# A change to a kernel

A Trainium2 kernel in raw Bass. Each change is traced through the code before it is run; then its result is given, and at the end why.

## The inputs

From the reference program:

~~~python
D_MODEL = 1024
BATCH = 1
SEQ = 512
DEPTH = 2
N_HEADS = 16
HEAD_DIM = 64
A_HEADS = 8
B_HEADS = 8
MOBA_BLOCK = 256
MOBA_TOPK = 3
MOBA_Q_CHUNK = 64
IDX_HEADS = 16
IDX_DIM = 64
DSA_TOPK_MAX = 256
DSA_Q_CHUNK = 128
DILATED_PATTERNS = ((128, 1), (512, 4), (2048, 16))
REL_BUCKETS = 32
REL_MAX_DIST = 128
D_FF = 2816
CONV_WIDTH = 3
RMS_EPS = 1e-6
DEPTH_2 = 1
CTX_LEN = 256
GRID_W = 64
BRANCH_WIDTH = 512
N_BRANCH = 3
A_KV_HEADS = 2
WINDOW = 128
B_KV_HEADS = 2
C_HEADS = 4
C_DK = 128
C_DV = 128
CHUNK = 64
BLOCK = 128
CONV_W = 3
ROPE_THETA = 10000.0
AXIS_ROPE_DIM = HEAD_DIM // 2
N_MOD = 6
EPS = 1e-6
NEG_BIG = -1e30
PROJ_SIZES = (A_HEADS * HEAD_DIM, A_KV_HEADS * HEAD_DIM, A_KV_HEADS * HEAD_DIM,
              B_HEADS * HEAD_DIM, B_KV_HEADS * HEAD_DIM, B_KV_HEADS * HEAD_DIM,
              C_HEADS * C_DK, C_HEADS * C_DK, C_HEADS * C_DK, C_HEADS * C_DV, C_HEADS * C_DV,
              N_BRANCH * D_MODEL)
PROJ_WIDTH = sum(PROJ_SIZES)
def setup_inputs(seed=0):
    out = dict(first_inputs(seed))
    for name, value in second_inputs(seed + 1).items():
        if name != "x":
            out[name + "_2"] = value
    return out
def setup_inputs(seed=0):
    import zlib
    import numpy as np
    out = dict(_drawn_inputs(seed))
    spreads = {}
    factors = {'idx_k_norm': 4.696,
     'attn_norm': 2.96,
     'final_norm': 2.809,
     'ctx_2': 4.4,
     'b_mod_2': 2.826,
     'norm_mix_2': 7.284,
     'norm_ffn_2': 9.971,
     'sink_a_2': 8.0,
     'qn_b_2': 8.0,
     'kn_b_2': 8.0,
     'gn_c_2': 8.0,
     'b_dw_2': 23.633}
    for name, (base, spread) in spreads.items():
        noise = np.random.default_rng([zlib.crc32(name.encode()), seed]).standard_normal(out[name].shape)
        drawn = base * np.exp(spread * noise) if base else spread * noise
        out[name] = jnp.asarray(drawn.astype(out[name].dtype))
    for name, factor in factors.items():
        out[name] = (out[name] * factor).astype(out[name].dtype)
    return out
~~~

## The kernel

This version passes the check below. Parts that the changes do not touch are left out, as marked.

~~~python
import math
from contextlib import ExitStack
import numpy as np
import concourse.bass as bass
from concourse import mybir
F = mybir.dt.float32
R = mybir.dt.float32r
U8 = mybir.dt.uint8
ALU = mybir.AluOpType
ACT = mybir.ActivationFunctionType
AX = mybir.AxisListType
S = 512
D = 1024
# ... lines 14 to 16 left out
CTX = 256
EPS = 1e-6
BIG = 1e30
LOW = -3e38
KEEP = 128
TOEP = 640
LEVELS = (64, 32, 16, 8, 4, 2, 1)
N_SLOT = HALF * 128
SM = {}
# ... lines 26 to 32 left out
CN = {}
# ... lines 34 to 73 left out
    def __init__(self, sem):
        self.sem, self.n, self.value, self.counting = sem, 0, {}, True
    def up(self, step, by=1):
        self.n += by
        self.value[step] = self.n
        return self.sem, by
    def at(self, step):
        return self.sem, 0 if self.counting else self.value[step]
# ... lines 82 to 88 left out
    def __init__(self, do):
        self.do, self.seen = do, {}
    def wait_ge(self, sem, value):
        if self.seen.get(id(sem), 0) < value:
            self.do.wait_ge(sem, value)
            self.seen[id(sem)] = value
def build(nc, t, out):
    ctx = ExitStack()
    with ctx:
        build_in(nc, t, out, ctx)
def build_in(nc, t, out, ctx):
    signals = []
    def signal(name):
        signals.append(Signal(ctx.enter_context(nc.semaphore(name))))
        return signals[-1]
# ... lines 104 to 106 left out
    top = [base0]
    def sb(name, shape, dt=F, at=None):
        n = int(np.prod(shape[1:])) * (1 if dt == U8 else 4)
        n = (n + 63) // 64 * 64
        if at is None:
            off = top[0]
            top[0] += n
        else:
# ... lines 115 to 122 stand in the diff
        return x.rearrange("p (i d) -> p i d", i=n)
    def in_blocks(x):
        return x.rearrange("p (i n) -> p i n", n=128)
# ... lines 126 to 139 left out
    sc1 = sb("sc1", [128, 64])
# ... lines 141 to 144 left out
    mn = sb("mn", [128, 16, 4])
    den = sb("den", [128, 16, 4])
# ... lines 147 to 151 left out
    top[0] = mark1
    tm = [sb(f"tm{i}", [128, S]) for i in range(4)]
    Sp = sb("Sp", [128, 2, S])
    Pr = sb("Pr", [128, 2, 2, S])
    PT = sb("PT", [128, 2, 4, S])
# ... lines 157 to 160 left out
    kT = sb("kT", [128, 3, S])
# ... lines 162 to 167 left out
    rl, wit = Pr, Sp[:, 0, :]
    top[0] = mark1
# ... lines 170 to 178 left out
    top[0] = mark1
    hcH = sb("hcH", [128, KD, CTX], R)
    hcL = sb("hcL", [128, KD, CTX], R)
    mixed2 = sb("mixed2", [128, 8, S])
# ... lines 183 to 213 stand in the diff
    qa = [in_blocks(sq[i][:, :]) for i in range(2)]
# ... lines 215 to 219 left out
    top[0] = mark3
# ... lines 221 to 223 left out
    top[0] = mark1
    mH, mL = sb("mH", [128, KD, S], R), sb("mL", [128, KD, S], R)
    def state(d, c):
        n_ = 4 * d + c
# ... lines 228 to 231 left out
        lo, hi = CN[name]
        return cn[:, lo + a:(hi if b is None else lo + b)]
    def M(name, a=0, b=None):
        lo, hi = SM[name]
        return sm[:, lo + a:(hi if b is None else lo + b)]
    ident = C("ident")
# ... lines 238 to 241 left out
    d_ctx, d_rope, d_band, d_dec, d_lm, d_out = (signal(f"d_{x}") for x in ("ctx", "rope", "band", "dec", "lm", "out"))
    w_hi, w_lo, gemm = signal("w_hi"), signal("w_lo"), signal("gemm")
    ev_a, ev_v = signal("ev_a"), signal("ev_v")
    eps_s, x_s, sq_s, ss_v, ss_p, tot = (signal(x) for x in ("eps_s", "x_s", "sq_s", "ss_v", "ss_p", "tot"))
    rs_ln, rs_s, hf_s, hh_s, hs_s, hl_v, hl_p = (
        signal(x) for x in ("rs_ln", "rs_s", "hf_s", "hh_s", "hs_s", "hl_v", "hl_p"))
    tab, tab_v = signal("tab"), signal("tab_v")
    ik_sq, ik_mm, ik_ln, ik_rs, ik_k, ik_t, ik_w = (
        signal(x) for x in ("ik_sq", "ik_mm", "ik_ln", "ik_rs", "ik_k", "ik_t", "ik_w"))
    sc_mm, sc_rl, sc_acc, tk_s = signal("sc_mm"), signal("sc_rl"), signal("sc_acc"), signal("tk_s")
    vt_mm, vt_c = signal("vt_mm"), signal("vt_c")
    at_s, at_bz, at_i, at_m, at_x, at_r, at_p, at_t, at_c, at_pv, at_fh, at_low = (
        signal("at_" + x) for x in ("s", "bz", "i", "m", "x", "r", "p", "t", "c", "pv", "fh", "low"))
    cv_a, cv_v, sg_a, sg_p, gh_s, gl_s = (signal(x) for x in ("cv_a", "cv_v", "sg_a", "sg_p", "gh_s", "gl_s"))
    sg2, sgv = signal("sg2"), signal("sgv")
    d_c, mo_c, mo_v = several("d_c", 2), signal("mo_c"), signal("mo_v")
    bl, rr_mm, rr_v, rr_a = signal("bl"), signal("rr_mm"), signal("rr_v"), signal("rr_a")
    rp_mm, rp_u, rp_c, rp_d = (signal(x) for x in ("rp_mm", "rp_u", "rp_c", "rp_d"))
    hn_s, hn_mm, hn_ln, hn_rs, hn_x = (signal(x) for x in ("hn_s", "hn_mm", "hn_ln", "hn_rs", "hn_x"))
    t6_mm, t6_c = signal("t6_mm"), signal("t6_c")
# ... lines 262 to 268 left out
        signal(x) for x in ("y_h", "y_lv", "y_lp", "m_g", "m_v", "m_p", "m_h", "m_l", "fin_s"))
    units = weight_units()
    at = {u: n for n, u in enumerate(units)}
# ... lines 272 to 281 left out
    def sp_raw(sp, n):
        if n < len(units):
            if n >= NR:
                sp.wait_ge(*low_at(n - NR))
            sp.do.dma_start(flat_of(rawb, n), t[units[n][0]][units[n][1]]).then_inc(*d_raw[n % NR].up(n, 16))
# ... lines 287 to 292 left out
    def ve_low(ve, n):
        if n < len(units):
            ve.wait_ge(*w_hi.at(n))
            ve.do.tensor_tensor(flat_of(wLb, n), flat_of(rawb, n), flat_of(wHb, n).bitcast(F),
                                ALU.subtract).then_inc(*w_lo.up(n))
# ... lines 298 to 311 left out
        for _ in pe_steps(pe, n, parts, size(n)[0]):
# ... lines 313 to 349 left out
    def ve_norm(ve, z, n, src, gain, scale, dH, dL, ready, shift=None):
# ... lines 351 to 365 left out
    def ac_norm(ac, z, n, dH, shift=None):
# ... lines 367 to 438 left out
        def __init__(self, layer, u, name, index, kind, c, half=0):
            self.layer, self.u, self.n, self.kind, self.c, self.half = layer, u, at[name, index], kind, c, half
            self.name, self.index = name, index
            self.bank = bank[2 + u % 2]
            self.ticks = KTS[name]
# ... lines 444 to 477 left out
    def follow(a, ticks, steps, index=None, keep=None):
# ... lines 479 to 623 left out
    def pe_index(pe, n):
        i, c, W = index_item(n)
# ... lines 626 to 633 left out
        for u in range(2):
            r0 = 64 * u
            ins = pe.do.matmul(bank[4 + 2 * (n % 2) + u][:, :W], qi(c)[r0:r0 + 64, i * 128:i * 128 + 128],
                               kiT[r0:r0 + 64, :W], start=True, stop=True)
        ins.then_inc(*sc_mm.up(n))
    def ac_index(ac, n):
        W = index_item(n)[2]
# ... lines 641 to 647 stand in the diff
        ve.wait_ge(*sc_rl.at(n))
        ve.wait_ge(*ik_w.at(0))
        for u in range(2):
            h = 2 * c + u
            w_ = wiR[:, i, h:h + 1]
# ... lines 653 to 663 left out
    def ve_keep(ve):
        for i in range(1, 4):
            ve.wait_ge(*tk_s.at((i, "c")))
            for r_ in range(KEEP // 8):
# ... lines 668 to 672 left out
                yield
# ... lines 674 to 865 stand in the diff
        def end_of(self, s):
# ... lines 867 to 869 left out
    def pe_pairs(pe, a):
        for s in range(35):
            if s < 32:
                p, i = s // 4, s % 4
                W = 128 * (i + 1)
# ... lines 875 to 908 left out
    def ac_pairs(ac, a):
        for s in range(35):
            if s < 32:
# ... lines 912 to 915 left out
                for u in range(2):
                    h = 2 * p + u
                    ac.wait_ge(*at_m.at((a.key, s, u)))
                    ac.do.activation(Pr[:, s % 2, u, :W], Sp[:, u, :W], ACT.Exp, scale=-1.0, bias=mn[:, h:h + 1, i],
                                     accum_out=den[:, h:h + 1, i]).then_inc(*at_x.up((a.key, s, u)))
            yield
            if (p := a.end_of(s - 2)) is not None:
                ac.wait_ge(*at_pv.at((a.key, p)))
                ac.do.activation(in_blocks(mixH[:, p, :]), turned(bank[6 + p % 2]), ACT.Copy).then_inc(*at_fh.up((a.key, p)))
            if 1 <= s <= 32:
                q = s - 1
                i = q % 4
                ac.wait_ge(*at_t.at((a.key, q)))
# ... lines 929 to 935 stand in the diff
        for s in range(35):
            if (p := a.end_of(s - 3)) is not None:
                ve.wait_ge(*at_fh.at((a.key, p)))
                ve.do.tensor_tensor(in_blocks(mixL[:, p, :]), turned(bank[6 + p % 2]), in_blocks(mixH[:, p, :]).bitcast(F),
                                    ALU.subtract).then_inc(*at_low.up((a.key, p)))
            if s < 32:
                p, i = s // 4, s % 4
                W = 128 * (i + 1)
# ... lines 944 to 990 left out
        def bias(h, i, s, u):
            if is_masked(a, s):
                ve.wait_ge(*at_bz.at((a.key, s, u)))
                return sq[u][:, :128 * (i + 1)]
            ve.wait_ge(*d_tm[h % 4].at((a.key, h)))
            return tm[h % 4][:, 384 - 128 * i:512]
        return bias
    def po_masked(po, a):
        steps = [s for s in range(32) if is_masked(a, s)]
# ... lines 1000 to 1040 left out
        first = 24 * layer + 12 * half
# ... lines 1042 to 1060 left out
        src = bass.AP(t["cvec"].tensor, r_ * D, [[0, 128], [1, D]])
# ... lines 1062 to 1083 left out
        up, down, z = f"up{layer}", f"dn{layer}", normed[layer]
# ... lines 1085 to 1115 left out
    def ac_ffn(ac, layer, shift=None):
        up, down, z = f"up{layer}", f"dn{layer}", normed[layer]
# ... lines 1118 to 1168 left out
    def ve_ffn(ve, layer, gain, shift=None, scale=None):
        up, down, z = f"up{layer}", f"dn{layer}", normed[layer]
# ... lines 1171 to 1215 left out
        up, down, z = f"up{layer}", f"dn{layer}", normed[layer]
# ... lines 1217 to 1231 left out
        up, down = f"up{layer}", f"dn{layer}"
# ... lines 1233 to 1282 left out
        out_, jobs = [], []
# ... lines 1284 to 1333 left out
    def pe_block2(pe):
# ... lines 1335 to 1339 left out
        for x in order2:
# ... lines 1341 to 1355 left out
            elif x[1] == "v" and x[4] == 1:
                g = x[2]
                pe.wait_ge(*ev_a.at((unit2("v", g, 0), "ctx")))
# ... lines 1359 to 1365 stand in the diff
                key = rope_key(*x[1:4])
# ... lines 1367 to 1369 left out
                if x[2] == 0:
                    pe.wait_ge(*ev_a.at(unit2(*x[1:4])))
# ... lines 1372 to 1385 left out
    def pe_turn6(pe, key, src, b0, b1):
        for c in range(6):
            ins = pe.do.transpose(b128((b0, b1)[c // 3], c % 3), src[:, c * 128:c * 128 + 128], ident)
        ins.then_inc(*t6_mm.up(key))
# ... lines 1390 to 1393 left out
    def ac_block2(ac):
# ... lines 1395 to 1407 left out
        for x in order2:
            if x[0] == "ctx":
                ac_scale(ac, "ctx", CTX)
                ac_norm(ac, "ctx", CTX, tiles(hcH), shift_c)
            elif x[0] == "unit":
                ac_high(ac, unit2(*x[1:4]) + 3)
            elif x[4] == 0:
                kind, g, c = x[1:4]
# ... lines 1416 to 1423 stand in the diff
                if (u := users.index((kind, g, c))):
                    ac.wait_ge(*rp_mm.at(rope_key(*users[u - 1])))
                    ac.wait_ge(*rp_c.at(rope_key(*users[u - 1])))
                ac.do.activation(qtmp[i], bank[b], ACT.Copy,
                                 scale=(-0.125, 1.0)[g] if kind == "q" else 1.0).then_inc(*ev_a.up(n))
# ... lines 1429 to 1448 left out
    def rotated(lane):
        lane.wait_ge(*rp_mm.at(rope_key(*ropes2[-1])))
        lane.wait_ge(*rp_c.at(rope_key(*ropes2[-1])))
# ... lines 1452 to 1459 left out
        ve.do.tensor_scalar(sc1[:, 40:48], M("sink"), -1.0, None, ALU.mult).then_inc(*bl.up("sink"))
# ... lines 1461 to 1482 left out
                ve_norm(ve, "ctx", CTX, lambda k: ctxT[:, k, :], lambda k: gc[:, k:k + 1], rs[:, :CTX], tiles(hcH),
                        tiles(hcL), lambda k: ve.wait_ge(*d_ctx.at(0)), shift_c)
# ... lines 1485 to 1506 left out
    def po_block2(po):
# ... lines 1508 to 1512 left out
        for x in order2:
            if x[0] == "ctx":
                po_norm(po, "ctx", CTX, tiles(hcH), tiles(hcL), shift_c)
            elif x[0] == "part" and is_rope(x[1], x[2], x[4]):
# ... lines 1517 to 1526 left out
                po.do.tensor_tensor(dst, dst, hf[r % 2][:], ALU.add).then_inc(*rp_d.up(key))
    def sp_block2(sp):
        ffn1_done(sp)
        sp.do.dma_start(ctxT, t["ctxT"]).then_inc(*d_ctx.up(0, 16))
        sp.do.dma_start(ropes[:], t["ropes"]).then_inc(*d_rope.up(0, 16))
        sp.do.dma_start(band[:], t["band"]).then_inc(*d_band.up(0, 16))
# ... lines 1533 to 1552 stand in the diff
        return both_d[i - 1] if i else None
    def turn_after(h, d):
# ... lines 1555 to 1561 stand in the diff
                out_ += [("ticks", h + 1, 4 if d == 0 else 2), ("lf", h, d)]
                out_ += [("v6", h, d)] if d == 0 else []
                out_ += [("tail", h - 1, d)] if d == 0 and h else []
# ... lines 1565 to 1578 left out
    def g_units(h):
        return [(at["win", 16 + h], "f"), (at["win", 24 + h], "v"), (at["win", 12 + h], "q"), (at["win", 20 + h], "b"),
                (at["win", 28 + h], "s")]
    def g_unit_before(n):
        every = [x for h in range(4) for x in g_units(h)]
# ... lines 1584 to 1586 left out
        return ev_a.at(n if what in "qs" else (n, "ctx"))
    def pe_heads(pe, h):
        for n, what in g_units(h) if h < 4 else ():
            if (p := g_unit_before(n)) is not None:
                pe.wait_ge(*g_read(*p))
            if what in "qs":
                yield from pe_steps(pe, n, [h_part(pe, "mix2", bank["qs".index(what)])], 2)
            else:
                yield from pe_steps(pe, n, [h_part(pe, "mix2", bank[0]), c_part(pe, bank[1][:, :CTX])], 1)
    def ac_heads(ac, h):
        for n, what in g_units(h) if h < 4 else ():
            for k in range(4 if what in "qs" else 8):
                if k == (3 if what in "qs" else 7):
                    ac_high(ac, n + 3)
                yield
            ac.wait_ge(*gemm.at(n))
            if what in "qs":
                if what == "q" and h >= 2:
                    ac.wait_ge(*g_o.at(h - 2))
                ac.do.activation(qts[h % 2][:] if what == "q" else yc[:, h, :], bank["qs".index(what)],
                                 ACT.Silu).then_inc(*ev_a.up(n))
                continue
            if h and what == "v":
                ac.wait_ge(*t6_mm.at(("h", h - 1)))
            elif h:
                ac.wait_ge(*g_fv.at((h - 1, "fb".index(what), 1)))
# ... lines 1613 to 1638 stand in the diff
                    pe.wait_ge(*g_E.at((*p, 1, 1)))
                for c in range(6):
                    ins = pe.do.transpose(b128(4 + c // 4, c % 4), lfc[:, c * 128:c * 128 + 128], ident)
                ins.then_inc(*g_lt.up((h, d)))
# ... lines 1643 to 1699 left out
            elif what == "use":
# ... lines 1701 to 1710 left out
                for c in range(4):
                    ins = pe.do.matmul(b128(pb, c), Z[z_][:, c, :], Z[z_][:, c, :], start=True, stop=True)
                ins.then_inc(*g_pm.up((h, d, mat)))
            elif what == "out":
                pe.wait_ge(*g_cp.at((h, 1, 7)))
                for c in range(4):
                    pe.wait_ge(*g_st.at((h, 1, 4)))
                    pe.wait_ge(*g_qa.at((h, 1)))
                    pe.do.matmul(b128(2, c), vr[:, c, :], scT[:, c, :], start=True, stop=False)
# ... lines 1720 to 1732 stand in the diff
                    ac.wait_ge(*g_kd.at((*p, 1)))
                ac.do.activation(t6[:], zc[d][:], ACT.Abs).then_inc(*g_fa.up((h, d, 0)))
                ac.wait_ge(*g_fa.at((h, d, 0)))
                ac.do.activation(t6[:], t6[:], ACT.Exp, scale=-1.0).then_inc(*g_fa.up((h, d, 1)))
# ... lines 1737 to 1785 left out
    def z_free(lane, h, d, mat):
# ... lines 1787 to 1789 left out
        elif mat >= 3:
# ... lines 1791 to 1797 stand in the diff
        ve.wait_ge(*d_lm.at(0))
        ve.do.tensor_copy(lmask[0][:], lmf[:, 0:8, :]).then_inc(*bl.up("lm0"))
        ve.do.tensor_copy(lmask[1][:], lmf[:, 8:15, :]).then_inc(*bl.up("lm1"))
# ... lines 1801 to 1811 stand in the diff
                if (p := turn_before(h, d)):
                    ve.wait_ge(*g_kv.at(p))
                    ve.wait_ge(*g_fe.at((*p, 1)))
                ve.do.scalar_tensor_tensor(lfc[:], zc[d][:], 0.0, t6[:], ALU.min, ALU.subtract).then_inc(*g_fv.up((h, d, 0)))
# ... lines 1816 to 1884 left out
    def po_recurrence(po):
        g_begin(po)
        for x in order_g:
# ... lines 1888 to 1897 left out
            elif what == "make":
# ... lines 1899 to 1903 left out
                pair_mult(po, halves(Z[mat % 2], b_), halves(E4[:, :, mat % 4, :], b_),
                          halves(in_blocks(kcc[d][:, 0:S]), b_), 1 - (1, 0)[d]).then_inc(*g_w2.up((h, d, mat)))
    def sp_recurrence(sp):
        g_begin(sp)
# ... lines 1908 to 1914 stand in the diff
        lane.wait_ge(*g_tz.at(3))
# ... lines 1916 to 2012 left out
    def sp_merge(sp):
        for m, br in merge2:
            sp_raw(sp, at["win", 32 + 8 * br + m] + 6)
            sp_raw(sp, at["wbr", 8 * br + m] + 6)
# ... lines 2017 to 2025 stand in the diff
        pe_ffn(pe, 0)
        pe_second(pe)
# ... lines 2028 to 2036 stand in the diff
    def scalar_program(ac):
# ... lines 2038 to 2041 left out
# ... lines 2042 to 2051 stand in the diff
    def vector_program(ve):
# ... lines 2053 to 2055 left out
        ve_second(ve)
# ... lines 2057 to 2066 stand in the diff
        for k in range(KD):
            ve.wait_ge(*x_s.at((("dn2", 1), k)))
            ve.do.scalar_tensor_tensor(xt(k), xt(k), M("final2", k, k + 1), rs[:], ALU.mult,
                                       ALU.mult).then_inc(*fin_s.up(k))
# ... lines 2071 to 2084 left out
    def sync_program(sp):
        sp_begin(sp)
        follow(E0, sp_fill(sp, 0), sp_tiles(sp, E0))
        sp_ffn(sp, 0)
# ... lines 2089 to 2094 stand in the diff
        for k in range(KD):
# ... lines 2096 to 2119 left out
def constants():
# ... lines 2121 to 2140 left out
        up = tt_ >= mid
        mf.append(np.where(up, (s >= mid) & (s <= tt_), (s > tt_) & (s < mid)))
        mb.append(np.where(up, (s >= mid) & (s < tt_), (s >= tt_) & (s < mid)))
        same = s // (2 * b) == tt_ // (2 * b)
# ... lines 2145 to 2162 left out
    ang = np.concatenate([(tpos // 64).astype(np.float32)[:, None] * inv, (tpos % 64).astype(np.float32)[:, None] * inv], 1)
    cs = np.stack([np.cos(ang), np.sin(ang)], 0).astype(np.float32)
    cs = np.repeat(cs, 2, axis=2).transpose(2, 0, 1)
# ... lines 2166 to 2174 stand in the diff
    return np.ascontiguousarray(w.reshape(K // 128, 128, N // 128, 128).transpose(2, 1, 0, 3)).reshape(
# ... lines 2176 to 2226 left out
def kernel(**inputs):
# ... lines 2228 to 2233 left out
    t["toep"] = nc.dram_tensor("toep", (32, TOEP), F, kind="Internal").ap()
# ... lines 2235 to 2239 left out
~~~

## The check

Each version is built for the chip and then run in the instruction-level simulator with its race detector on. The run must end, and the outputs must be finite and agree with the reference within bounds. A version can fail by a data race, a semaphore race, a deadlock, NaN or inf, wrong values, a read of memory that it has not written, or a refusal by the build. The simulator fills memory that was never written with NaN and refuses most reads of bytes that still belong to an earlier tile. The race detector takes semaphore waits and drains, with what follows from them, as order. Queue order serves between TensorE's matmuls and transposes, except in the row-tile case below; on another engine it does not order a compute instruction's write after an earlier compute instruction's read, whatever the distance. It also counts as data races, when nothing orders them, two engines on one PSUM bank and 32-partition quadrant, reads included; two matmuls from different row tiles of one tiling mode into one bank and quadrant; and two Pool instructions in which different Q7 cores both read or both write the same 16 partitions, the cores being counted from each operand's start partition. A wait on an engine's compute instruction covers its earlier compute instructions. Most reads of SBUF or PSUM bytes last written under another tensor's name are refused, padding included.

## Change 1, to the kernel above

~~~diff
--- before.py
+++ after.py
@@ -115,8 +115,9 @@
             off = at
         assert off + n <= nc.sbuf_usable_end, (name, off + n)
         return nc.alloc_sbuf_tensor_at(name, list(shape), dt, offset=off)
-    ps = [ctx.enter_context(nc.psum_tensor(f"ps{i}", [128, 1024], F)) for i in range(4)]
-    bank = [ps[i // 2][:, (i % 2) * 512:(i % 2) * 512 + 512] for i in range(8)]
+    psum = ctx.enter_context(nc.psum_tensor("psum", [128, 4096], F))
+    ps = [psum[:, i * 1024:i * 1024 + 1024] for i in range(4)]
+    bank = [psum[:, i * 512:i * 512 + 512] for i in range(8)]
     def b128(b, c):
         return bank[b][:, c * 128:c * 128 + 128]
     def b3(x, n):
@@ -183,31 +184,35 @@
     yc_at = top[0]
     yc = sb("yc", [128, 4, S])
     mark3 = top[0]
-    Sp2 = [sb(f"Sq{i}", [128, 641]) for i in range(2)]
-    Pr2 = [sb(f"Pq{i}", [128, 768]) for i in range(3)]
-    PT2 = [sb("PU", [128, 6, S])]
+    zc = [sb(f"zc{i}", [128, 768]) for i in range(2)]
+    vc = sb("vc", [128, 768])
+    qts = [sb("qt0", [128, S])]
+    mark4 = top[0]
+    SP = sb("SP", [128, 2, 2, 769])
+    PU_at = top[0]
+    PU = sb("PU", [128, 12, 128])
     aqT = sb("aqT", [128, 4, S])
     bqT = sb("bqT", [128, 4, S])
-    akT, bkT = sb("akT", [128, 768], at=yc_at), sb("bkT", [128, 768])
+    akT, bkT = [sb(f"{x}kT", [128, 768], at=yc_at + 2048 + 3072 * i) for i, x in enumerate("ab")]
     avR, bvR = [[sb(f"{x}{i}", [128, 3, 128], at=tails[2 * (x == "bvR") + i]) for i in range(2)]
                 for x in ("avR", "bvR")]
-    ropes = sb("ropes", [128, 2, S], at=yc_at + 3072)
-    band = sb("band", [128, 1152])
+    ropes = sb("ropes", [128, 2, S], at=PU_at)
+    band = sb("band", [128, 640])
+    nothing = sb("nothing", [128, 768])
+    vtmp = [SP[:, 0, g, 0:768] for g in range(2)]
     ctxT = mixed2[:, :, :].rearrange("p a b -> p (a b)")[:, 0:2048].rearrange("p (k n) -> p k n", k=8)
     qtmp = [mixed2[:, 4 + i, :] for i in range(4)]
     rr = ssum
-    top[0] = mark3
+    top[0] = mark4
     decR = sb("decR", [128, 2, 1024], R)
     uR = sb("uR", [128, 2, 128], R, at=tails[0])
     lmask = [sb(f"lmask{i}", [128, 8 - i, 128], U8, at=tails[1 + i]) for i in range(2)]
-    zc = [sb(f"zc{i}", [128, 768]) for i in range(2)]
-    vc = sb("vc", [128, 768])
     t6, lfc = sb("t6", [128, 768]), sb("lfc", [128, 768])
     lfH, lfL = sb("lfH", [128, 6, 128], R), sb("lfL", [128, 6, 128], R)
     kcc = [sb(f"kcc{i}", [128, 768]) for i in range(2)]
     kd = lfc[:, :].rearrange("p (c n) -> p c n", n=128)
     vr = sb("vr", [128, 6, 128])
-    qts = [sb(f"qt{i}", [128, S]) for i in range(2)]
+    qts.append(sb("qt1", [128, S]))
     E4 = sb("E4", [128, 4, 4, 128])
     Z = [in_blocks(ssum[:, :]), in_blocks(hf[1][:, :])]
     scT = in_blocks(hf[0][:, :])
@@ -641,7 +646,7 @@
         ac.wait_ge(*sc_mm.at(n))
         if n >= 2:
             ac.wait_ge(*sc_acc.at((n - 2, 1)))
-        ac.do.activation(rl[:, n % 2, :, :W], ps[2 + n % 2][:, :].rearrange("p (u n) -> p u n", u=2)[:, :, :W], ACT.Relu,
+        ac.do.activation(rl[:, n % 2, :, :W], ps[2 + n % 2].rearrange("p (u n) -> p u n", u=2)[:, :, :W], ACT.Relu,
                          scale=0.125).then_inc(*sc_rl.up(n))
     def ve_index(ve, n):
         i, c, W = index_item(n)
@@ -674,192 +679,151 @@
             ve.wait_ge(*tk_s.at((i, KEEP // 8 - 1, "r")))
             ve.do.tensor_scalar(sco[i][:], sco[i][:], -2e38, BIG, ALU.is_gt, ALU.mult).then_inc(*tk_s.up(i))
             yield
-    class Plan:
-        def __init__(self, key, items, lead, Sp, Pr, PT, slots):
-            self.key, self.items, self.lead = key, items, lead
-            self.Sp, self.Pr, self.PT, self.slots = Sp, Pr, PT, slots
-            self.heads = sorted({h for h, _ in items})
-            self.ends = {q: h for h, q in {h: q for q, (h, _) in enumerate(items)}.items()}
-        def width(self, q):
-            return 128 * len(self.slots(*self.items[q]))
-    def local(i):
-        return max(i - 1, 0), min(i + 1, 3)
-    def slots2(h, i):
-        lo, hi = local(i)
-        return list(range(6)) if h >= 8 else [0, 1] + [2 + b for b in range(lo, hi + 1)]
-    W2 = Plan("W2", [(h, i) for h in range(8) for i in range(4)], 1, Sp2, Pr2, PT2, slots2)
-    G2 = Plan("G2", [(h, i) for h in range(8, 16) for i in range(4)], 0, Sp2, Pr2, PT2, slots2)
-    before = {"G2": W2}
-    def with_bias(a):
-        return a.key != "G2"
-    def scores_read(a, q):
-        return (at_m if with_bias(a) else at_x).at((a.key, q))
-    def qk_ready(pe, a, h):
-        pe.wait_ge(*rp_d.at(("q", h // 8, h % 4)))
-        pe.wait_ge(*rp_d.at(("k", h // 8)))
-        if h < 8:
-            pe.wait_ge(*ev_a.at((at["win", 4], "ctx")))
+    wide_n = 32
+    def wide_at(s):
+        return s // 16, s % 16 // 4, s % 4
+    def wide_parts(s, u):
+        g, _, i = wide_at(s)
+        if g:
+            blocks, runs = ([0, 1, 2, 3, 4, 5], [4, 2]) if u == 0 else ([4, 5, 0, 1, 2, 3], [2, 4])
         else:
-            pe.wait_ge(*hn_x.at(("kc", 1)))
-    def qk_parts(a, h, i):
-        g, h = h // 8, h % 8
-        p0 = 64 * (h // 4)
-        q = (aqT, bqT)[g][p0:p0 + 64, h % 4, i * 128:i * 128 + 128]
-        k = (akT, bkT)[g][p0:p0 + 64, :]
-        if g == 1:
-            return [(q, k[:, 0:512], 0, 512), (q, k[:, 512:768], 512, 256)]
-        lo, hi = local(i)
-        parts = [(q, k[:, 512:768], 0, 256), (q, k[:, lo * 128:lo * 128 + 256], 256, 256)]
-        if hi - lo == 2:
-            parts.append((q, k[:, hi * 128:hi * 128 + 128], 512, 128))
-        return parts
-    def v_rows(a, h, b):
-        g = h // 8
-        blk_ = b if g else (4 + b if b < 2 else b - 2)
-        return (avR, bvR)[g][blk_ // 3][:, blk_ % 3, :]
-    def v_ready(pe, a, h):
-        pe.wait_ge(*t6_c.at((h // 8, 0)))
-        pe.wait_ge(*t6_c.at((h // 8, 1)))
-    def out_free(a, h):
-        k = a.heads.index(h)
+            blocks = [b for b in (i - 1, i) if b >= 0] + [4, 5] + [b for b in (i + 1,) if b < 4]
+            runs = [len(blocks[:blocks.index(4)]), 2] + [1] * (i < 3)
+        return blocks, (1024 if u == 0 else 1920 if g == 0 and i == 0 else 1792), runs
+    def wide_width(s):
+        return 128 * len(wide_parts(s, 0)[0])
+    def wide_groups(s):
+        every = [(u, k) for u in range(2) for k in range(len(wide_parts(s, u)[0]))]
+        return [every[n:n + 4] for n in range(0, len(every), 4)]
+    wide_turns = [(s, n) for s in range(wide_n) for n in range(len(wide_groups(s)))]
+    def v_rows(g, b):
+        return (avR, bvR)[g][b // 3][:, b % 3, :]
+    def pe_wide_turn(pe, s, n):
+        k = wide_turns.index((s, n))
         if k >= 2:
-            return a, a.heads[k - 2]
-        if a.key in before:
-            b = before[a.key]
-            return b, b.heads[k - 2 + len(b.heads)]
-        return None
-    def out_read(a, h):
-        return (ev_v, ev_a)[h % 2].at((a.key, h))
-    def pe_attention(pe, a):
-        n = len(a.items)
-        for step in range(n + 4):
-            if step < n:
-                h, i = a.items[step]
-                if step >= 2:
-                    pe.wait_ge(*scores_read(a, step - 2))
-                elif a.key in before:
-                    b = before[a.key]
-                    pe.wait_ge(*scores_read(b, len(b.items) - 2 + step))
-                qk_ready(pe, a, h)
-                for lhsT, rhs, col, w_ in qk_parts(a, h, i):
-                    ins = pe.do.matmul(ps[step % 2][:, col:col + w_], lhsT, rhs, start=True, stop=True)
-                ins.then_inc(*at_s.up((a.key, step)))
-            if step >= 3 and step - 3 in a.ends:
-                h = a.ends[step - 3]
-                z, ob = h % len(a.PT), 6 + h % 2
-                if (f := out_free(a, h)) is not None:
-                    pe.wait_ge(*out_read(*f))
-                v_ready(pe, a, h)
-                cover = {}
-                for i in range(4):
-                    for b in a.slots(h, i):
-                        cover.setdefault(b, []).append(i)
-                order = sorted(cover, key=lambda b: -len(cover[b]))
-                pe.wait_ge(*at_c.at((a.key, step - 3)))
-                for b in order:
-                    lo, hi = 128 * cover[b][0], 128 * cover[b][-1] + 128
-                    ins = pe.do.matmul(bank[ob][:, lo:hi], v_rows(a, h, b), a.PT[z][:, b, lo:hi],
-                                       start=b == order[0], stop=b == order[-1])
-                ins.then_inc(*at_pv.up((a.key, h)))
-            if 2 <= step <= n + 1:
-                q = step - 2
-                T = ps[2]
-                pe.wait_ge(*at_p.at((a.key, q)))
-                if q:
-                    pe.wait_ge(*at_c.at((a.key, q - 1)))
-                elif a.key in before:
-                    b = before[a.key]
-                    pe.wait_ge(*at_c.at((b.key, len(b.items) - 1)))
-                for n_ in range(len(a.slots(*a.items[q]))):
-                    c_ = n_ * 128
-                    ins = pe.do.transpose(T[:, c_:c_ + 128], a.Pr[q % 3][:, a.lead + c_:a.lead + c_ + 128], ident)
-                ins.then_inc(*at_t.up((a.key, q)))
+            pe.wait_ge(*at_c.at(("wide", *wide_turns[k - 2])))
+        pe.wait_ge(*at_p.at(("wide", s, 1)))
+        for e, (u, x) in enumerate(wide_groups(s)[n]):
+            c_ = 1 + 128 * x
+            ins = pe.do.transpose(bank[5 + k % 2][:, e * 128:e * 128 + 128], SP[:, s % 2, u, c_:c_ + 128], ident)
+        ins.then_inc(*at_t.up(("wide", s, n)))
+    def pe_wide(pe):
+        for s in range(wide_n + 2):
+            if s < wide_n:
+                g, c, i = wide_at(s)
+                if s:
+                    pe.wait_ge(*at_m.at(("wide", s - 1, 1)))
+                pe.wait_ge(*rp_d.at(("q", g, c)))
+                pe.wait_ge(*rp_d.at(("k", g)))
+                if g:
+                    pe.wait_ge(*hn_x.at(("kc", 1)))
+                else:
+                    pe.wait_ge(*ev_a.at((at["win", 4], "ctx")))
+                done = [0, 0]
+                for r in range(len(wide_parts(s, 0)[2])):
+                    for u in range(2):
+                        blocks, at0, runs = wide_parts(s, u)
+                        w_, b, r0 = 128 * runs[r], blocks[done[u]], 64 * u
+                        o = at0 + 128 * done[u]
+                        ins = pe.do.matmul(psum[:, o:o + w_], (aqT, bqT)[g][r0:r0 + 64, c, i * 128:i * 128 + 128],
+                                           (akT, bkT)[g][r0:r0 + 64, b * 128:b * 128 + w_], start=True, stop=True)
+                        done[u] += runs[r]
+                ins.then_inc(*at_s.up(("wide", s)))
+            if s >= 2:
+                q = s - 2
+                g, c, i = wide_at(q)
+                if i == 0 and q:
+                    pe.wait_ge(*at_fh.at(("wide", q // 4 - 1)))
+                pe.wait_ge(*t6_c.at((g, 0)))
+                pe.wait_ge(*t6_c.at((g, 1)))
+                pe.wait_ge(*at_c.at(("wide", q, len(wide_groups(q)) - 1)))
+                parts = [wide_parts(q, u)[0] for u in range(2)]
+                nb = len(parts[0])
+                for k in range(nb):
+                    for u in range(2):
+                        c0 = 64 * u
+                        ins = pe.do.matmul(bank[7][c0:c0 + 64, 128 * i:128 * i + 128], v_rows(g, parts[u][k])[:, c0:c0 + 64],
+                                           PU[:, u * nb + k, :], start=k == 0, stop=k == nb - 1)
+                ins.then_inc(*at_pv.up(("wide", q)))
+            if 1 <= s <= wide_n:
+                pe_wide_turn(pe, s - 1, 0)
+                pe_wide_turn(pe, s - 1, 1)
             yield
-    def runs_of(bs):
-        runs = []
-        for n_, b in enumerate(bs):
-            if runs and b == runs[-1][1] + runs[-1][2]:
-                runs[-1][2] += 1
-            else:
-                runs.append([n_, b, 1])
-        return runs
-    def ac_attention(ac, a):
-        n = len(a.items)
-        for step in range(n + 4):
-            if step >= 3 and step - 3 in a.ends:
-                ac_out(ac, a, a.ends[step - 3])
-            if 2 <= step <= n + 1:
-                q = step - 2
-                h, i = a.items[q]
-                z, T = h % len(a.PT), ps[2]
-                ac.wait_ge(*at_t.at((a.key, q)))
-                k = a.heads.index(h) - len(a.PT)
-                if k >= 0:
-                    ac.wait_ge(*at_pv.at((a.key, a.heads[k])))
-                elif a.key in before:
-                    b = before[a.key]
-                    ac.wait_ge(*at_pv.at((b.key, b.heads[k + len(b.heads)])))
-                for n_, b, w_ in runs_of(a.slots(h, i)):
-                    ins = ac.do.activation(a.PT[z][:, b:b + w_, i * 128:i * 128 + 128],
-                                           in_blocks(T[:, n_ * 128:(n_ + w_) * 128]), ACT.Copy)
-                ins.then_inc(*at_c.up((a.key, q)))
-            if step < n:
-                h, i = a.items[step]
-                W = a.width(step)
-                ac.wait_ge(*at_m.at((a.key, step)))
-                if step >= 3:
-                    ac.wait_ge(*at_t.at((a.key, step - 3)))
-                elif a.key in before:
-                    b = before[a.key]
-                    ac.wait_ge(*at_t.at((b.key, len(b.items) - 1)))
-                src = a.Sp[step % 2][:, :a.lead + W] if with_bias(a) else ps[step % 2][:, :W]
-                ac.do.activation(a.Pr[step % 3][:, :a.lead + W], src, ACT.Exp, scale=-1.0, bias=mn[:, h:h + 1, i],
-                                 accum_out=den[:, h:h + 1, i]).then_inc(*at_x.up((a.key, step)))
+            if 1 <= s <= wide_n:
+                for n in range(2, len(wide_groups(s - 1))):
+                    pe_wide_turn(pe, s - 1, n)
             yield
-    def ac_out(ac, a, h):
-        ac.wait_ge(*at_pv.at((a.key, h)))
-        if h % 2:
-            p0 = 64 * (h % 8 // 4)
-            ac.do.activation(mixed2[p0:p0 + 64, 4 * (h // 8) + h % 4, :], bank[6 + h % 2][p0:p0 + 64, :],
-                             ACT.Copy).then_inc(*ev_a.up((a.key, h)))
-    def ve_attention(ve, a, bias):
-        n = len(a.items)
-        for step in range(n + 4):
-            if step < n:
-                h, i = a.items[step]
-                W, j = a.width(step), step % 2
-                mcol = mn[:, h:h + 1, i]
-                ve.wait_ge(*at_s.at((a.key, step)))
-                if not with_bias(a):
-                    ve.do.tensor_reduce(mcol, ps[j][:, :W], AX.X, ALU.min).then_inc(*at_m.up((a.key, step)))
+    def ac_wide_turn(ac, s, n):
+        k = wide_turns.index((s, n))
+        w_ = len(wide_groups(s)[n])
+        ac.wait_ge(*at_t.at(("wide", s, n)))
+        if s:
+            ac.wait_ge(*at_pv.at(("wide", s - 1)))
+        ac.do.activation(PU[:, 4 * n:4 * n + w_, :], bank[5 + k % 2][:, :128 * w_].rearrange("p (e n) -> p e n", n=128),
+                         ACT.Copy).then_inc(*at_c.up(("wide", s, n)))
+    def ac_wide(ac):
+        for s in range(wide_n + 2):
+            if s < wide_n:
+                g, c, i = wide_at(s)
+                lo, hi = g, 1 + wide_width(s)
+                for u in range(2):
+                    h = 8 * g + 2 * c + u
+                    ac.wait_ge(*at_m.at(("wide", s, u)))
+                    ac.do.activation(SP[:, s % 2, u, lo:hi], SP[:, s % 2, u, lo:hi], ACT.Exp, scale=-1.0,
+                                     bias=mn[:, h:h + 1, i], accum_out=den[:, h:h + 1, i]).then_inc(*at_x.up(("wide", s, u)))
+            if 1 <= s <= wide_n:
+                if s == 1:
+                    rotated(ac)
+                ac_wide_turn(ac, s - 1, 0)
+                ac_wide_turn(ac, s - 1, 1)
+            yield
+            if 1 <= s <= wide_n:
+                for n in range(2, len(wide_groups(s - 1))):
+                    ac_wide_turn(ac, s - 1, n)
+            if s >= 2 and (s - 2) % 4 == 3:
+                q = s - 2
+                g, c, _ = wide_at(q)
+                ac.wait_ge(*at_pv.at(("wide", q)))
+                ac.do.activation(mixed2[:, 4 * g + c, :], bank[7], ACT.Copy).then_inc(*at_fh.up(("wide", q // 4)))
+            yield
+    def ve_wide(ve):
+        for s in range(wide_n + 2):
+            if s < wide_n:
+                g, c, i = wide_at(s)
+                W = wide_width(s)
+                ve.wait_ge(*at_s.at(("wide", s)))
+                ve.wait_ge(*d_band.at(0))
+                if s >= 2:
+                    ve.wait_ge(*at_t.at(("wide", s - 2, len(wide_groups(s - 2)) - 1)))
                 else:
-                    if step >= 2:
-                        ve.wait_ge(*at_x.at((a.key, step - 2)))
-                    elif a.key in before:
-                        b = before[a.key]
-                        ve.wait_ge(*at_x.at((b.key, len(b.items) - 2 + step)))
-                    first = BIG
-                    if a.lead:
-                        first = sc1[:, 40 + h:41 + h]
-                        ve.do.tensor_copy(a.Sp[j][:, 0:1], first).then_inc(*at_i.up((a.key, step)))
-                    ve.do.tensor_tensor_reduce(a.Sp[j][:, a.lead:a.lead + W], ps[j][:, :W], bias(h, i, step), 1.0,
-                                               first, ALU.add, ALU.min, mcol).then_inc(*at_m.up((a.key, step)))
-            if step >= 3 and step - 3 in a.ends:
-                h = a.ends[step - 3]
-                if h % 2 == 0:
-                    p0 = 64 * (h % 8 // 4)
-                    ve.wait_ge(*at_pv.at((a.key, h)))
-                    ve.do.tensor_copy(mixed2[p0:p0 + 64, 4 * (h // 8) + h % 4, :],
-                                      bank[6 + h % 2][p0:p0 + 64, :]).then_inc(*ev_v.up((a.key, h)))
-            if 1 <= step <= n:
-                h, i = a.items[step - 1]
-                p_ = a.Pr[(step - 1) % 3][:, a.lead:a.lead + a.width(step - 1)]
-                dcol = den[:, h:h + 1, i]
-                ve.wait_ge(*at_x.at((a.key, step - 1)))
-                ve.do.reciprocal(dcol, dcol).then_inc(*at_r.up((a.key, step - 1)))
-                ve.wait_ge(*at_r.at((a.key, step - 1)))
-                ve.do.tensor_scalar(p_, p_, dcol, None, ALU.mult).then_inc(*at_p.up((a.key, step - 1)))
+                    ve.wait_ge(*t6_mm.at(1))
+                for u in range(2):
+                    h = 8 * g + 2 * c + u
+                    sink = sc1[:, 40 + c + 4 * u:41 + c + 4 * u]
+                    if g == 0:
+                        ve.do.tensor_copy(SP[:, s % 2, u, 0:1], sink).then_inc(*at_i.up(("wide", s, u)))
+                    bias = nothing[:, 0:W] if g else band[:, 128:640] if i == 0 else band[:, 0:W]
+                    o = wide_parts(s, u)[1]
+                    ve.do.tensor_tensor_reduce(SP[:, s % 2, u, 1:1 + W], psum[:, o:o + W], bias, 1.0, BIG if g else sink,
+                                               ALU.add, ALU.min, mn[:, h:h + 1, i]).then_inc(*at_m.up(("wide", s, u)))
             yield
+            if s < wide_n:
+                g, c, i = wide_at(s)
+                W = wide_width(s)
+                h = 8 * g + 2 * c
+                ve.wait_ge(*at_x.at(("wide", s, 0)))
+                ve.wait_ge(*at_x.at(("wide", s, 1)))
+                dcol = den[:, h:h + 2, i]
+                ve.do.reciprocal(dcol, dcol).then_inc(*at_r.up(("wide", s)))
+                ve.wait_ge(*at_r.at(("wide", s)))
+                for u in range(2):
+                    p_ = SP[:, s % 2, u, 1:1 + W]
+                    ve.do.tensor_scalar(p_, p_, den[:, h + u:h + u + 1, i], None, ALU.mult).then_inc(*at_p.up(("wide", s, u)))
+            yield
+    def beside(steps, more):
+        for n, _ in enumerate(steps):
+            if n % 2 == 0 and 2 <= n < 66:
+                more()
     class Pairs:
         def __init__(self, key, layer):
             self.key, self.layer, self.n = key, layer, 32
@@ -929,7 +893,7 @@
                 if i == 0 and q:
                     ac.wait_ge(*at_pv.at((a.key, q // 4 - 1)))
                 ac.do.activation(PT[:, :, 0:i + 1, i * 128:i * 128 + 128],
-                                 ps[2][:, :].rearrange("p (u b n) -> p u b n", u=2, b=4)[:, :, 0:i + 1, :],
+                                 ps[2].rearrange("p (u b n) -> p u b n", u=2, b=4)[:, :, 0:i + 1, :],
                                  ACT.Copy).then_inc(*at_c.up((a.key, q)))
             yield
     def ve_pairs(ve, a, bias):
@@ -1359,7 +1323,7 @@
                 for y in (4, 5):
                     if y in read:
                         pe.wait_ge(*read[y])
-                pe_turn6(pe, g, Pr2[g], 4, 5)
+                pe_turn6(pe, g, vtmp[g], 4, 5)
                 read[4], read[5] = t6_c.at((g, 0)), t6_c.at((g, 1))
             elif is_rope(x[1], x[2], x[4]):
                 r, src, _ = rope_of(*x[1:4])
@@ -1416,8 +1380,8 @@
                 n, (b, b1) = unit2(kind, g, c), banks2(kind, c)
                 ac.wait_ge(*gemm.at(n))
                 if kind == "v":
-                    ac.do.activation(Pr2[g][:, 0:S], bank[b], ACT.Copy).then_inc(*ev_a.up(n))
-                    ac.do.activation(Pr2[g][:, S:768], bank[b1][:, :CTX], ACT.Copy).then_inc(*ev_a.up((n, "ctx")))
+                    ac.do.activation(vtmp[g][:, 0:S], bank[b], ACT.Copy).then_inc(*ev_a.up(n))
+                    ac.do.activation(vtmp[g][:, S:768], bank[b1][:, :CTX], ACT.Copy).then_inc(*ev_a.up((n, "ctx")))
                     continue
                 i = g if kind == "k" else c
                 users = [y for y in ropes2 if (y[1] if y[0] == "k" else y[2]) == i]
@@ -1533,20 +1497,10 @@
         for x in order2:
             if x[0] == "unit":
                 sp_raw(sp, unit2(*x[1:4]) + 6)
-    def ve_banded(ve):
-        def bias(h, i, step):
-            lo, hi = local(i)
-            n_ = 256 + 128 * (hi - lo + 1)
-            ve.wait_ge(*d_band.at(0))
-            return band[:, 640:640 + n_] if i == 0 else band[:, 0:n_]
-        return bias
     def g_begin(lane):
-        lane.wait_ge(*at_pv.at(("G2", 15)))
-        lane.wait_ge(*ev_a.at(("G2", 15)))
-        lane.wait_ge(*ev_v.at(("G2", 14)))
-        lane.wait_ge(*at_x.at(("G2", 31)))
-        lane.wait_ge(*at_p.at(("G2", 31)))
-        lane.wait_ge(*at_c.at(("G2", 31)))
+        lane.wait_ge(*at_pv.at(("wide", wide_n - 1)))
+        lane.wait_ge(*at_fh.at(("wide", wide_n // 4 - 1)))
+        lane.wait_ge(*at_p.at(("wide", wide_n - 1, 1)))
     both_d = [(h, d) for h in range(4) for d in range(2)]
     def turn_before(h, d):
         i = both_d.index((h, d))
@@ -1555,7 +1509,7 @@
         i = both_d.index((h, d))
         return both_d[i + 1] if i < 7 else None
     def g_order():
-        out_ = [("ticks", 0, 9), ("fa", 0, 0), ("ticks", 0, 8), ("fb", 0, 0), ("ticks", 0, 99)]
+        out_ = [("ticks", 0, 99), ("fa", 0, 0), ("fb", 0, 0)]
         for h in range(4):
             for d in range(2):
                 nxt = turn_after(h, d)
@@ -1613,26 +1567,25 @@
             dst = {"f": zc[0], "b": zc[1], "v": vc}[what]
             ac.do.activation(dst[:, 0:S], bank[0], ACT.Copy).then_inc(*ev_a.up(n))
             ac.do.activation(dst[:, S:768], bank[1][:, :CTX], ACT.Copy).then_inc(*ev_a.up((n, "ctx")))
-    def quiet_heads(h, step):
+    def ve_heads(ve, h):
         for n, what in g_units(h) if h < 4 else ():
             for k in range(4 if what in "qs" else 8):
                 if k == (3 if what in "qs" else 7):
-                    step(n)
+                    ve_low(ve, n + 3)
                 yield
-    def ticks(gens, make, h, n):
+    def ticks(gens, make, lane, h, n):
         if h not in gens:
-            gens[h] = make(h)
+            gens[h] = make(lane, h)
         for _ in range(n):
             next(gens[h], None)
     def z_done(lane, h, d):
         lane.wait_ge(*ev_a.at((at["win", (16, 20)[d] + h], "ctx")))
-    def pe_recurrence(pe):
+    def pe_recurrence(pe, gens):
         g_begin(pe)
-        gens = {}
         for x in order_g:
             what, h, d = x[0], x[1], x[2] if len(x) > 2 else None
             if what == "ticks":
-                ticks(gens, lambda h_: pe_heads(pe, h_), h, d)
+                ticks(gens, pe_heads, pe, h, d)
             elif what == "lf":
                 pe.wait_ge(*g_fv.at((h, d, 0)))
                 if (p := turn_before(h, d)):
@@ -1720,13 +1673,12 @@
                     pe.do.matmul(b128(2, c), state(0, c), qa[0][:, c, :], start=False, stop=False)
                     ins = pe.do.matmul(b128(2, c), state(1, c), qa[1][:, c, :], start=False, stop=True)
                 ins.then_inc(*g_o.up(h))
-    def ac_recurrence(ac):
+    def ac_recurrence(ac, gens):
         g_begin(ac)
-        gens = {}
         for x in order_g:
             what, h, d = x[0], x[1], x[2] if len(x) > 2 else None
             if what == "ticks":
-                ticks(gens, lambda h_: ac_heads(ac, h_), h, d)
+                ticks(gens, ac_heads, ac, h, d)
             elif what == "fa":
                 z_done(ac, h, d)
                 if (p := turn_before(h, d)):
@@ -1791,7 +1743,7 @@
             lane.wait_ge(*g_pm.at((h, d, mat - 2)))
         elif p:
             lane.wait_ge(*g_pm.at((*p, 7 if mat == 1 else 6)))
-    def ve_recurrence(ve):
+    def ve_recurrence(ve, gens):
         g_begin(ve)
         ve.wait_ge(*d_dec.at(0))
         ve.do.tensor_copy(decR[:, :, :].rearrange("p a b -> p (a b)"), e4f).then_inc(*bl.up("dec"))
@@ -1801,11 +1753,11 @@
         ve.do.tensor_copy(uR[:, 0, :], C("uf")).then_inc(*bl.up("u0"))
         ve.do.tensor_copy(uR[:, 1, :], C("ub")).then_inc(*bl.up("u1"))
         ve.wait_ge(*bl.at("lm1"))
-        gens, scored = {}, None
+        scored = None
         for x in order_g:
             what, h, d = x[0], x[1], x[2] if len(x) > 2 else None
             if what == "ticks":
-                ticks(gens, lambda h_: quiet_heads(h_, lambda n: ve_low(ve, n + 3)), h, d)
+                ticks(gens, ve_heads, ve, h, d)
             elif what == "fb":
                 ve.wait_ge(*g_fa.at((h, d, 2)))
                 z_done(ve, h, d)
@@ -1908,7 +1860,7 @@
         sp.do.dma_start(e4f, t["decay"].rearrange("p a b -> p (a b)")).then_inc(*d_dec.up(0, 16))
         sp.wait_ge(*bl.at("dec"))
         sp.do.dma_start(lmf, t["lmask"]).then_inc(*d_lm.up(0, 16))
-        for h in range(4):
+        for h in range(1, 4):
             for n, _ in g_units(h):
                 sp_raw(sp, n + 6)
     def g_end(lane):
@@ -2017,9 +1969,6 @@
         sp_units(sp, "wout", 0, 8)
     def shift_f(k):
         return modT[:, 24 + k, 0:1]
-    def alone(steps):
-        for _ in steps:
-            pass
     def tensor_program(pe):
         pe_begin(pe)
         follow(E0, pe_fill(pe, 0), pe_pairs(pe, E0), lambda n: pe_index(pe, n))
@@ -2028,9 +1977,9 @@
         follow(C1, pe_fill(pe, 1), pe_pairs(pe, C1))
         pe_ffn(pe, 1)
         pe_block2(pe)
-        alone(pe_attention(pe, W2))
-        alone(pe_attention(pe, G2))
-        pe_recurrence(pe)
+        gens = {}
+        beside(pe_wide(pe), lambda: ticks(gens, pe_heads, pe, 0, 1))
+        pe_recurrence(pe, gens)
         pe_merge(pe)
         pe_ffn(pe, 2)
         pe_total(pe, "final", S)
@@ -2042,10 +1991,9 @@
         follow(C1, ac_fill(ac, 1), ac_pairs(ac, C1))
         ac_ffn(ac, 1)
         ac_block2(ac)
-        alone(ac_attention(ac, W2))
-        rotated(ac)
-        alone(ac_attention(ac, G2))
-        ac_recurrence(ac)
+        gens = {}
+        beside(ac_wide(ac), lambda: ticks(gens, ac_heads, ac, 0, 1))
+        ac_recurrence(ac, gens)
         ac_merge(ac)
         ac_ffn(ac, 2, shift_f)
         ac_scale(ac, "final", S)
@@ -2057,10 +2005,11 @@
         follow(C1, ve_fill(ve, 1), ve_pairs(ve, C1, ve_toeplitz(ve, C1)))
         ve_ffn(ve, 1, gain_of("ffn1"))
         ve_block2(ve)
-        alone(ve_attention(ve, W2, ve_banded(ve)))
-        rotated(ve)
-        alone(ve_attention(ve, G2, None))
-        ve_recurrence(ve)
+        ve.do.memset(nothing[:], 0.0).then_inc(*bl.up("nothing"))
+        ve.wait_ge(*bl.at("nothing"))
+        gens = {}
+        beside(ve_wide(ve), lambda: ticks(gens, ve_heads, ve, 0, 1))
+        ve_recurrence(ve, gens)
         ve_merge(ve)
         ve_ffn(ve, 2, lambda k: gf[:, k:k + 1], shift_f, lambda m: modT[:, 40 + m, 0:1])
         ve.wait_ge(*rs_s.at("final"))
@@ -2089,6 +2038,8 @@
         follow(C1, sp_fill(sp, 1), sp_tiles(sp, C1))
         sp_ffn(sp, 1)
         sp_block2(sp)
+        for n, _ in g_units(0):
+            sp_raw(sp, n + 6)
         sp_recurrence(sp)
         sp_merge(sp)
         sp_ffn(sp, 2)
@@ -2166,9 +2117,9 @@
     cs = np.concatenate([cs, cs], 0)
     j = np.arange(384)
     near = np.where(np.abs(j[None, :] - 128 - i[:, None]) <= 128, 0.0, BIG)
-    band = np.zeros((128, 1152), np.float32)
-    band[:, 256:640] = near
-    band[:, 896:] = near[:, 128:]
+    band = np.zeros((128, 640), np.float32)
+    band[:, 0:256] = near[:, 0:256]
+    band[:, 512:640] = near[:, 256:384]
     return {"consts": c, "decay": np.stack([np.concatenate(mf, 1), np.concatenate(mb, 1)], 1).astype(np.float32), "lmask": msk, "onehot": oh, "maskrow": mr, "ropes": np.ascontiguousarray(cs), "band": band}
 def pack(w, kt=None):
     K, N = w.shape
~~~

### Trace

1. The hunks, in order.
- PSUM becomes one tensor `psum` [128, 4096]; `ps` and `bank` become views of it.
- SBUF: `zc`, `vc`, `qt0` move below `mark4`. `SP`, `PU`, `nothing` are new, `band` shrinks to 640, `akT`/`bkT` sit in `yc`, `ropes` lies over `PU`, and `vtmp` views `SP`. Recurrence tiles start at `mark4`.
- `ac_index` and `ac_pairs` drop a `[:, :]` on `ps`.
- `Plan`/`*_attention` are replaced by `pe_wide`, `ac_wide`, `ve_wide`, `beside`. Banks 2 to 4 take scores, 5 and 6 transposes, 7 the output; semaphores are `at_*` with keys `"wide"`.
- `pe_turn6` and the `"v"` copies use `vtmp` instead of `Pr2`.
- `ve_banded` goes; `g_begin` waits on the wide keys.
- `g_order`, the `ticks` signature, `ve_heads`, and the recurrence functions with `gens` change so that head 0's projections run beside attention.
- `sp` issues the loads `n + 6` for head 0's units before `sp_recurrence`.
- The programs call `beside`; a memset of `nothing` is added; the `band` constant is rebuilt.

2. PSUM views. `bank[i]` is columns 512i to 512i+511 of 4096 fp32, which is 16 KiB per partition and 8 banks of 2 KiB. Old `ps[i//2]` halves give the same addresses. This closes.

3. SBUF size of the attention region above `mark3`. Old: 2×2624 + 3×3072 + 12288 + 2×8192 + 3072 + 4608 = 50816. New: 6144 + 3072 + 2048 + 12352 + 6144 + 16384 + 2560 + 3072 = 51776, so growth is 960 bytes. The total against the limit cannot be formed, since `mark3` rests on lines left out. `akT` and `bkT` take `yc_at`+2048 to +8192, exactly the last three rows of `yc`. Head 0's early `"s"` output goes to `yc[:, 0, :]`, bytes 0 to 2047, so it misses the keys.

4. Could `PU` copies overwrite `ropes` too early? `ac_wide` calls `rotated(ac)` at s = 1 before its first turn, and that waits `rp_mm` and `rp_c` of the last rope. The printed lines support this order; the exact reader of `ropes` is left out.

5. Could `ve_wide` overwrite `vtmp` in `SP[:, 0]` early? At s = 0 and 1 it waits `t6_mm.at(1)`, the later transposes, and TensorE instructions up to that one are covered. From s = 2 it waits `at_t` of the last turn of s−2. This closes the slot reuse.

6. Band values. For i = 1 the blocks are [0, 1, 4, 5, 2] and `band[:, 0:640]` is near(0:256), zeros(256), near(256:384). For i = 0 the blocks are [0, 4, 5, 1] and `band[:, 128:640]` starts with the diagonal block. For i = 3 the blocks are [2, 3, 4, 5] with `band[:, 0:512]`. All agree. `nothing` is written by the memset and waited on before use.

7. Scores in PSUM, by hand. `pe_wide` loops `for r` outside and `for u in range(2)` inside, with `r0 = 64 * u` and K = 64. So u = 0 uses SBUF partitions 0 to 63 and u = 1 uses 64 to 127: two different row tiles of the 64-row tiling. M is 128, so every matmul writes all four quadrants.
- s = 0 (g 0, i 0): runs [1, 2, 1]. u 0 covers 1024 to 1535, bank 2. u 1 starts at 1920: bank 3 for 1920 to 2047, then bank 4 to 2431. No bank is shared.
- s = 1 (g 0, i 1): runs [2, 2, 1]. u 0: 1024–1279 and 1280–1535 in bank 2, then 1536–1663 in bank 3. u 1 from 1792: 1792–2047 in bank 3, then 2048–2303 and 2304–2431 in bank 4. Bank 3 is written by both row tiles.
- s = 3 (i 3): runs [2, 2]. u 0 bank 2 only; u 1 banks 3 and 4. No bank is shared.
- s = 16 to 31 (g 1): u 0 runs [4, 2] give bank 2, then 1536–1791 in bank 3. u 1 runs [2, 4] give 1792–2047 in bank 3, then bank 4. Bank 3 is again shared.

8. Is anything between the two bank 3 writes? At s = 1 the issue order is u0 bank 2, u1 bank 3, u0 bank 2, u1 bank 4, u0 bank 3, u1 bank 4. At s = 16 it is u0 bank 2, u1 bank 3, u0 bank 3, u1 bank 4, so the two are adjacent. The waits `at_m`, `rp_d`, `ev_a` or `hn_x` stand before the `for r` loop, and the only increment, `ins.then_inc(*at_s.up(("wide", s)))`, comes after it. No wait separates the two. The columns are disjoint, but the Trainium skill's PSUM page says different row tiles may not access one bank at once and that software must order them; it reports a collision for disjoint matmul outputs as well. The check does not take queue order across row tiles. The suspicion becomes a finding: a race in bank 3, all quadrants.

9. Does the intermediate work at s = 1 repair this? The instructions in between belong to the same two row tiles and signal nothing, so they add no semaphore order. Starting u 1 at 1920 for i = 0 keeps its three runs inside banks; it does nothing for i = 1 or 2.

10. Output matmuls. K = 128, with `c0 = 64 * u` choosing columns, so the u 0 and u 1 outputs lie in quadrants 0–1 and 2–3 of bank 7. These are column tiles with all rows, which may share a bank. `start` at each i clears bits, not data, of earlier finished i columns, and the accumulation for one i ends before the next. This holds.

11. `PU` and turns. For i = 1 there are 10 (u, k) pairs, groups of 4, 4, 2; banks 5 and 6 alternate by k. The transposer waits `at_c` of turn k−2, and the copier waits `at_pv` of s−1 before overwriting `PU`. Output reads wait on the last group's `at_c`. This closes.

12. Bank 4 at s = 0 follows the `t6_c` reads of banks 4 and 5, while `t6_c` is waited on only from s = 2. Whether the later ropes' waits in block 2 already cover it rests on lines left out, so nothing is concluded.

13. Ranking. The bank 3 conflict occurs first at s = 1 and recurs at every i = 1, 2 of the first group and every step of the second. It depends on no schedule of other engines. No build refusal or deadlock shows in the printed lines. The forecast is a data race on PSUM between row tiles, reported in `pe_wide`.

Verdict before the run: it fails with a data race (chance of passing: 9 in 100).

### Result

The version failed with a data race.

~~~text
PsumBankConflict: PSUM bank conflict (core 0): PE WRITE(psum) and the earlier PE WRITE(psum) both use PSUM bank 3, partitions 0-31, and nothing orders them: the earlier instruction is PE instruction #6078 and engine PE is only synchronized with PE instructions through #6076. PSUM collision: two Tensor Engine matmuls from different row tiles (stationary operands at SBUF partitions 64 and 0, tiling mode 64x128) write the same PSUM bank quadrant (partitions 0-127 and 0-127) without ordering. The PE array runs different row tiles of one tiling mode concurrently; on trn2 this is NRT error 1004 (PSUM_COLLISION) at 4 or more fp32 columns per matmul and silently wrong sums at 1-2 columns.
Prior Instruction I-7983 :  PE Matmult out=[dt.float32@psum_set+1792:[[4096, 128], [1, 256]]] in=[dt.float32@akT_123_set+49152:[[768, 64], [1, 256]], dt.float32@aqT_121_set+131200:[[2048, 64], [1, 128]]] start_tensor_calc=True stop_tensor_calc=True tile_size=(64, 128) tile_position=(64, 0) 
Current Instruction I-7986 :  PE Matmult out=[dt.float32@psum_set+1536:[[4096, 128], [1, 128]]] in=[dt.float32@akT_123_set+256:[[768, 64], [1, 128]], dt.float32@aqT_121_set+128:[[2048, 64], [1, 128]]] start_tensor_calc=True stop_tensor_calc=True tile_size=(64, 128) tile_position=(0, 0) 
~~~

## Trying a fix

Step 8 found this. I-7983 is u 1's bank 3 write at column 1792, row tile 64; I-7986 is u 0's at 1536, row tile 0. Both belong to s = 1. Two widths of 640 or 768 share three banks, so a semaphore must order these writes.

~~~diff
--- before.py
+++ after.py
@@ -726,6 +726,10 @@
                         w_, b, r0 = 128 * runs[r], blocks[done[u]], 64 * u
                         o = at0 + 128 * done[u]
+                        if u == 0 and r == len(runs) - 1:
+                            pe.wait_ge(*at_s.at(("wide", s, 1)))
                         ins = pe.do.matmul(psum[:, o:o + w_], (aqT, bqT)[g][r0:r0 + 64, c, i * 128:i * 128 + 128],
                                            (akT, bkT)[g][r0:r0 + 64, b * 128:b * 128 + w_], start=True, stop=True)
+                        if u == 1 and r == 0:
+                            ins.then_inc(*at_s.up(("wide", s, 1)))
                         done[u] += runs[r]
                 ins.then_inc(*at_s.up(("wide", s)))
~~~

Only the first run of u 1 touches bank 3, and only the last run of u 0 can. The wait now orders them; `at_m` orders the next step. Every step has at least two runs, so the added increment comes before its wait and on another matmul than the final one. `at_s` gains 32 counts, all from TensorE in order. Faults hidden later, in tile reuse or the recurrence's overlays, remain the main risk. Chance of passing: 72 in 100.

The patched version passed the check.

The run confirms that a wait on `at_s` between the two row tiles is enough for the check; it was not run on a chip. A semaphore was not the only way: the check also takes a drain as order. The patch cures the fault and adds more order than needed: in the eight steps of g 0 with i = 0 or 3, u 0's last run stays in bank 2, yet waits. It gives up any overlap between u 1's first and u 0's last run.

## Why change 1 failed

The deciding rule is on the Trainium skill's PSUM page: two row tiles of one tiling mode may not access one bank at once, and software must order them.

Before the change, `qk_parts` took one head per step, so one row tile, with p0 = 64 * (h // 4). A step reused `ps[step % 2]` only after the wait on `scores_read` of the step two before.

A chip could be harmed wherever the two runs overlap in time: at `s = 1` they are 128 and 256 columns wide. Whether they overlap there, with two other matmuls issued between them, is not shown.

The trace in hindsight. Steps 7 and 8 decided it, and step 9 rightly kept the instructions in between from counting as order. Step 8 overreads one point: the page's collisions at disjoint columns were measured between two different engines, while its bar on row tiles is on the bank and quadrant. The 960-byte growth in step 3 recounts (50816 to 51776). Steps 3, 4 and 12 rested partly on left-out lines. The patched version's pass settles the total SBUF space and, under the simulator's rules, the `ropes` overlap and bank 4 after `t6_c`.

To carry over. When matmuls of different row tiles of one tiling mode, such as SBUF partitions 0–63 and 64–127, write into packed PSUM columns, compute the bank of every run for each shape of step. Where both row tiles reach one bank and quadrant, look for a completion wait between them, disjoint columns or not.
